# A change to a kernel

A Trainium2 kernel in raw Bass. Each change is traced through the code before it is run; then its result is given, and at the end why.

## The inputs

From the reference program:

~~~python
D_MODEL = 2048
BATCH = 1
SEQ = 256
DEPTH = 2
DEC_BATCH = 1
DEC_SEQ = 64
PAST_LEN = 512
CHUNK = 64
QBLOCK = 128
HEAD_DIM = 64
MIX_WIDTH = D_MODEL
GROUP_WIDTH = MIX_WIDTH // 4
A_HEADS = GROUP_WIDTH // HEAD_DIM
A_KV_HEADS = 2
A_WINDOW = 128
A_WIN_CHUNKS = A_WINDOW // CHUNK
B_HEADS = 4
B_QK_DIM = 64
B_V_DIM = GROUP_WIDTH // B_HEADS
C_HEADS = 8
C_Q_RANK = 384
C_KV_RANK = 128
C_NOPE = 64
C_ROPE = 32
C_V_DIM = GROUP_WIDTH // C_HEADS
ROPE_THETA = 10000.0
D_HEADS = 8
D_HEAD_DIM = GROUP_WIDTH // D_HEADS
D_FF = 4 * D_MODEL
PLE_DIM = 256
NORM_EPS = 1e-6
NEG = -1e30
IN_SPLITS = (A_HEADS * HEAD_DIM, A_KV_HEADS * HEAD_DIM, A_KV_HEADS * HEAD_DIM,
             B_HEADS * 2 * B_QK_DIM, B_HEADS * 2 * B_QK_DIM, B_HEADS * B_V_DIM,
             C_Q_RANK, C_KV_RANK, C_ROPE,
             D_HEADS * D_HEAD_DIM, D_HEADS * D_HEAD_DIM, D_HEADS * D_HEAD_DIM, D_HEADS)
IN_WIDTH = sum(IN_SPLITS)
kernel_name = 'hybrid_stream_encoder_step'
~~~

The reference program's inputs, by name, type and shape:

~~~text
x_prompt: float32 [1, 256, 2048]
x_sample: float32 [1, 64, 2048]
p_prompt: float32 [2, 1, 256, 256]
p_sample: float32 [2, 1, 64, 256]
cache_a_k: float32 [2, 1, 128, 2, 64]
cache_a_v: float32 [2, 1, 128, 2, 64]
cache_b_k: float32 [2, 1, 512, 4, 2, 64]
cache_b_v: float32 [2, 1, 512, 4, 128]
cache_c_kv: float32 [2, 1, 512, 128]
cache_c_krope: float32 [2, 1, 512, 32]
cache_d_k: float32 [2, 1, 512, 8, 64]
cache_d_v: float32 [2, 1, 512, 8, 64]
cache_d_logf: float32 [2, 1, 512, 8]
g_mix: float32 [2, 2048]
w_in: float32 [2, 2048, 4392]
a_gq: float32 [2, 64]
a_gk: float32 [2, 64]
a_sinks: float32 [2, 8]
b_gq: float32 [2, 64]
b_gk: float32 [2, 64]
b_lq1: float32 [2, 64]
b_lk1: float32 [2, 64]
b_lq2: float32 [2, 64]
b_lk2: float32 [2, 64]
b_gout: float32 [2, 128]
c_gcq: float32 [2, 384]
c_wq_up: float32 [2, 384, 768]
c_gckv: float32 [2, 128]
c_wkv_up: float32 [2, 128, 1024]
c_gqn: float32 [2, 64]
c_gkn: float32 [2, 64]
c_gqr: float32 [2, 32]
c_gkr: float32 [2, 32]
d_gq: float32 [2, 64]
d_gk: float32 [2, 64]
d_bf: float32 [2, 8]
w_out: float32 [2, 2048, 2048]
g_mlp: float32 [2, 2048]
w_up: float32 [2, 2048, 8192]
w_down: float32 [2, 8192, 2048]
g_ple: float32 [2, 2048]
w_ple: float32 [2, 256, 2048]
w_ple_gate: float32 [2, 2048, 2048]
~~~

## The kernel

This version passes the check below. Parts that the changes do not touch are left out, as marked.

~~~python
import concourse.bass as bass
from concourse import mybir
from contextlib import ExitStack
DM, SEQ, DSEQ, PAST, DEPTH = 2048, 256, 64, 512, 2
TOK = SEQ + DSEQ
CHUNK, WINDOW = 64, 128
HD = 64
ROPE, CQR, CKVR = 32, 384, 128
FF, PLE = 8192, 256
EPS = 1e-6
NEG = -1e30
KB = DM // 128
UK = 2
XW = 256 + 128
RING = 4
FG = FF // DM
# ... lines 17 to 30 left out
GROUPS = "AABBCCDD"
# ... lines 32 to 34 left out
ITEMS = [(j, maps, col, w) for j, g in enumerate(GROUPS) for maps, col, w in items_of(g)]
N_ITEMS = len(ITEMS)
N_MAPS = MAPS * len(GROUPS)
def build(nc, I, O):
# ... lines 39 to 42 left out
    with ctx:
# ... lines 44 to 53 left out
        def sem(name):
            return ctx.enter_context(nc.semaphore(name))
# ... lines 56 to 59 left out
        hid = sb("hid", [128, KB, TOK])
# ... lines 61 to 79 left out
        xhi = sb("xhi", [128, KB, TOK], f32r, at)
        xlo = sb("xlo", [128, KB, TOK], f32r, at + 4 * KB * TOK + 64)
# ... lines 82 to 90 left out
        gains = sb("gains", [128, 3, KB])
# ... lines 92 to 124 left out
        xsave = nc.dram_tensor("xsave", (128, KB, TOK), f32).ap()
        assert top[0] <= nc.sbuf_usable_end
        sq = prob[:, :, :].rearrange("p a b -> p (a b)")
        ps = ctx.enter_context(nc.psum_tensor("ps", [128, 8, 512], f32))
# ... lines 129 to 139 left out
        unit_used = sem("unit_used")
        bank_full = sem("bank_full")
        half_free = sem("half_free")
        wout_full = sem("wout_full")
        wout_added = sem("wout_added")
        hid_ready = sem("hid_ready")
        gained = sem("gained")
        xsplit = sem("xsplit")
# ... lines 148 to 153 stand in the diff
        rms_summed = sem("rms_summed")
        rms_ready = sem("rms_ready")
# ... lines 156 to 159 left out
        proj_copied = sem("proj_copied")
        sq_ready = sem("sq_ready")
        gate_squares = sem("gate_squares")
# ... lines 163 to 184 left out
        out_ready = sem("out_ready")
        out_copied = sem("out_copied")
        job_out = sem("job_out")
# ... lines 188 to 211 left out
        UNITS, TAIL0 = 408, 108
        TAIL = UNITS - TAIL0
        MLP0 = TAIL0 + 8
        Q_MLP, Q_PLE = MLP0 // RING, MLP0 // RING + 16 * FG
        SLOT = UNITS // RING
        CHUNKS = 44
# ... lines 218 to 223 left out
               "C": [(9, 4, 4, 256, 0), (10, 8, 2, 288, 256)]}
        CHUNK_AT = {c[0]: c for cs in WIN.values() for c in cs}
# ... lines 226 to 241 stand in the diff
            return [(no, u, t) for no, units, _, _, _ in WIN[g] for u in range(units) for t in range(3)]
        AT, OUT_AT = {}, {}
        STREAM = [(no, u) for no, u, t in pieces("A") if t == 0]
        N_UP = len(STREAM)
        N_WU = sum(c[1] for c in CHUNK_AT.values())
        _todo = pieces("B") + pieces("D") + pieces("C")
        for _j, _places in FILL.items():
# ... lines 249 to 253 left out
        for _round, _jobs in enumerate(((4, 5), (6, 7))):
            _n, _parts = 0, OUT_PARTS[_round]
            for _j in _jobs:
                for _place, _w in OUT_FILL[_j].items():
                    if (_j, _place) in LAT_AT:
                        STREAM += [("lat", 4 * LAT_AT[_j, _place] + i) for i in range(4)]
                    OUT_AT[_j, _place] = [(_round, (_n + i) // _parts, (_n + i) % _parts) for i in range(_w)]
                    STREAM += [(f"out{r}", b // OUT_UNIT[r]) for r, b, part in OUT_AT[_j, _place]
                               if part == 0 and b % OUT_UNIT[r] == 0]
                    _n += _w
            assert _n == KB * _parts
        assert len(STREAM) == TAIL0
        POS = {unit: i for i, unit in enumerate(STREAM)}
        LEAD = 3
        HALVES = {place: [POS[no, u] + LEAD for no, u, t in todo if t == 2 and POS[no, u] + LEAD < N_WU]
                  for place, todo in AT.items()}
# ... lines 270 to 273 left out
        for _j in range(len(GROUPS)):
            for _place in ("norm", "lat", "prep", "PREP", "copied", "S0", "T0", "V0", "S1", "T1", "V1",
                           "T2", "V2", "T3", "V3", "PV", "out", "OT"):
                _n += sum(t == 2 for no, u, t in AT.get((_j, _place), []))
                _n += 4 * ((_j, _place) in LAT_AT)
                _n += sum(part == OUT_PARTS[r] - 1 and b % OUT_UNIT[r] == OUT_UNIT[r] - 1
                          for r, b, part in OUT_AT.get((_j, _place), []))
                USED[_j, _place] = _n
        KEYS_AT = {j: USED[j - 1, "PREP"] + RING if j else RING for j in range(len(GROUPS))}
        VALUES_AT = {j: USED[j - 1, "PV"] + RING if j else RING for j in range(len(GROUPS))}
        STORE_AT = {g: USED[j, "PREP"] + RING for g, j in (("A", 0), ("B", 2), ("C", 4), ("D", 6))}
# ... lines 285 to 290 stand in the diff
            return 0 if no == 1 else 5
        NORM = {n: i for i, n in enumerate(["A", "B", "O2", "O3", "C", "L4", "L5", "D"])}
        N_NORM = len(NORM)
        PREP = {}
        for j, g in enumerate(GROUPS):
            PREP[j] = [("q", m) for m in range(MAPS)]
            PREP[j] += [(k, m) for m in (range(1) if g == "A" else range(MAPS)) for k in ("kc", "kn")]
            if j == 4:
                PREP["lat"] = [("cq", 0), ("cq", 1), ("cq", 2), ("ckvc", 0), ("ckvn", 0)]
        ORDER = [0, 1, 2, 3, "lat", 4, 5, 6, 7]
# ... lines 301 to 314 left out
        def transposed(it):
            b = 2 * (ITEMS[it][1][-1] % 2)
# ... lines 317 to 362 left out
        def _(sp):
            def hold(s, value):
                sp.wait_ge(s, value)
                sp.sem_inc(sp_passed, 1)
            def load(l, q4, u, dst_cols, src, tail=False):
                s = u % RING
                if tail:
                    sp.wait_ge(lo_ready, l * HL + N_WU + 4 * q4 + u + 1 - TAIL0 - RING)
# ... lines 371 to 376 left out
            def chunk(l, q4, w, rows, cols, ncol, kb):
                for u in range(KB // kb):
                    src = w[l, bass.ds(rows + u * kb * 128, kb * 128), bass.ds(cols, ncol)]
                    load(l, q4, u, kb * ncol, src.rearrange("(a p) n -> p a n", p=128), True)
            def first_loads(l):
                sp.wait_ge(half_free, l * CHUNKS + 2)
# ... lines 383 to 385 left out
                with nc.allow_non_contiguous_dma("feature-major gains"):
                    for i, name in enumerate(("g_mlp", "g_ple")):
                        sp.dma_start(gains[:, 1 + i, :], I[name][l, :].rearrange("(a p) -> p a", p=128)).then_inc(vec_loaded, 16)
                sp.dma_start(flog[:, 0:4, :], I["cache_d_logf"][l, 0, :, :].rearrange("(t p) h -> p t h", p=128))\
                    .then_inc(fc_loaded, 16)
            def load_keys(l, j):
                g, hh = GROUPS[j], j % 2
# ... lines 393 to 400 left out
                elif hh == 0:
                    sp.dma_start(kcache[:, :, 0:CKVR], I["cache_c_kv"][l, 0].rearrange("(t p) d -> p t d", p=128))\
                        .then_inc(kc_loaded, 16)
                    sp.dma_start(kcache[:, :, CKVR:CKVR + ROPE],
# ... lines 405 to 411 stand in the diff
                    src = (I["cache_b_v"][l, 0].rearrange("(t p) h d -> p t (h d)", p=128) if g == "B"
                           else I["cache_d_v"][l, 0].rearrange("(t p) h d -> p t (h d)", p=128))
# ... lines 414 to 472 left out
            with sp.Fori(0, DEPTH) as l:
                hold(job_out, l * 8 + 1)
                with nc.allow_non_contiguous_dma("feature-major gains"):
                    sp.dma_start(gains[:, 0, :], I["g_mix"][l, :].rearrange("(a p) -> p a", p=128)).then_inc(mix_loaded, 16)
                for i, (no, u) in enumerate(STREAM):
                    beside(l, i)
                    if no == "lat":
                        hh, part = u // 4, u % 4
# ... lines 481 to 514 left out
            for tile in range(2):
                sp.wait_ge(y_copied, 4 * (tile + 1))
                sp.dma_start(O["y_prompt"][0, tile * 128:(tile + 1) * 128, :],
                             hid[:, :, :].rearrange("p a b -> p (a b)")[:, tile * DM:(tile + 1) * DM]).then_inc(x_loaded, 16)
# ... lines 519 to 524 left out
        def _(pool):
            def hold(s, value):
                pool.wait_ge(s, value)
                pool.sem_inc(pool_passed, 1)
# ... lines 529 to 532 left out
            with pool.Fori(0, DEPTH) as l:
                def lower_in_place(n, cols):
                    s = n % RING
                    hold(hi_ready, l * HL + n + 1)
                    for c in range(0, cols, LO_COLS):
                        w = min(LO_COLS, cols - c)
                        last = nc.gpsimd.tensor_tensor(rlo[:, s, c:c + w], ring[:, s, c:c + w],
                                                       whi[:, s, c:c + w].bitcast(f32), ALU.subtract)
                    last.then_inc(lo_ready, 1)
# ... lines 542 to 548 stand in the diff
                    for c in range(0, 1024, LO_COLS):
                        last = nc.gpsimd.tensor_tensor(wlo[:, s, c:c + LO_COLS], ring[:, s, c:c + LO_COLS],
                                                       whi[:, s, c:c + LO_COLS].bitcast(f32), ALU.subtract)
                    last.then_inc(lo_ready, 1)
                hold(ext_ready, 4 * l + 4)
                with pool.Fori(0, TAIL // RING) as u4:
# ... lines 555 to 560 left out
        def _(pe):
            mm = nc.tensor.matmul
            def hold(s, value):
                pe.wait_ge(s, value)
                pe.sem_inc(pe_passed, 1)
# ... lines 566 to 568 left out
            def tail_unit(l, q4, u):
                hold(lo_ready, l * HL + N_WU + 4 * q4 + u + 1 - TAIL0)
                return [w[:, u % RING, :].rearrange("p (a n) -> p a n", a=UK) for w in (whi, wlo)]
            def product(out, w, k, m, x2, start, stop):
                (hi, lo), (xh, xl), cols = w, x2, slice(m * 128, (m + 1) * 128)
                mm(out, lo[:, k, cols], xh, start=start, stop=False)
# ... lines 575 to 592 left out
            def x_block(k):
                return xhi[:, k, :], xlo[:, k, :]
# ... lines 595 to 598 left out
            def transpose_embeddings(l):
                hold(ple_loaded, 32 * (l + 1))
                hold(half_free, l * CHUNKS + 4)
# ... lines 602 to 605 left out
            def rms_feature(l, p, half):
                hold(acc_ready, l * 3 + p + 1)
                mm(ps[:, 4 * half + 3, 0:TOK], ones[:, :], acc[:, 0:TOK], start=True, stop=True).then_inc(rms_summed, 1)
# ... lines 609 to 616 stand in the diff
                        hold(xsplit, l * KB + min(KB, (u + 1) * nk))
                hi, lo = (w[:, n % RING, 0:nk * ncol].rearrange("p (a n) -> p a n", a=nk) for w in (whi, rlo))
                out = ps[:, chunk_bank(no) + t, 0:ncol]
                for k in range(nk):
                    kk = u * nk + k
                    head = xw[:, kk, t * 128:(t + 1) * 128]
                    mm(out, head, lo[:, k, :], start=(kk == 0), stop=False)
                    if t < 2:
                        mm(out, xv[:, kk, t * 128:(t + 1) * 128], hi[:, k, :], start=False, stop=False)
                    last = mm(out, head, hi[:, k, :], start=False, stop=(kk == KB - 1))
                if t == 2:
                    last.then_inc(unit_used, 1)
                elif u == units - 1:
# ... lines 630 to 636 stand in the diff
                    hold(hid_copied, l * 16 + 8)
                k0, k1 = OUT_K[r]
                per_unit = OUT_UNIT[r]
                at = POS[f"out{r}", b // per_unit]
                if b % per_unit == 0 and part == 0:
                    unit(l, at)
# ... lines 643 to 649 stand in the diff
                for no, u, t in AT.get((j, place), []):
                    w_in_piece(l, no, u, t)
                for r, b, part in OUT_AT.get((j, place), []):
                    w_out_block(l, r, b, part)
            def tr(out, in_):
                return nc.tensor.transpose(out, in_, ident[0:in_.shape[0], 0:in_.shape[0]])
            def prep(l, j):
                g = GROUPS[j] if j != "lat" else None
                for i, (what, m) in enumerate(PREP[j]):
# ... lines 659 to 677 left out
            def latents(l, hh):
                hold(pad_cleared, l + 1)
                a, d = prep_waits(l, "lat", len(PREP["lat"]))
# ... lines 681 to 728 left out
            def score_map(l, q):
# ... lines 730 to 732 left out
                k0, ns = PAST - cached_keys(g), samples(g)
# ... lines 734 to 764 left out
            def weigh_values(l, it):
# ... lines 766 to 777 left out
                mm(ps[:, 4, 2 * w:3 * w], probT[:, 256:384], values(j, col, w, 6), start=False, stop=True)\
                    .then_inc(out_ready, 1)
# ... lines 780 to 927 left out
        def prep_target(j, what, m, b):
# ... lines 929 to 939 left out
            k0 = PAST - cached_keys(GROUPS[j])
            return kT[0:K, m, k0:PAST], ps[0:K, b, k0:PAST]
# ... lines 942 to 944 left out
        def _(act):
            A = nc.scalar.activation
            def halves(l, units):
                for n in units:
                    s = n % RING
                    _, _, nk, ncol, _ = CHUNK_AT[STREAM[n][0]]
                    act.wait_ge(raw_loaded[s], 16 * (l * SLOT + n // RING + 1))
                    act.wait_ge(unit_used, l * UNITS + n + 1)
                    A(whi[:, s, 0:nk * ncol], ring[:, s, 0:nk * ncol], ACT.Copy).then_inc(hi_ready, 1)
            def gain_pass(l):
                halves(l, (0,))
                act.wait_ge(half_free, l * CHUNKS + 2)
                for b in range(KB):
                    A(xw[:, b, 0:TOK], x[:, b, :], ACT.Copy, scale=gains[:, 0, b:b + 1]).then_inc(gained, 1)
                    if b in (2, 5, 8):
                        halves(l, (b // 3 + 1,))
            def upper_halves(l, n, slots=range(RING)):
                for s in slots:
# ... lines 963 to 968 stand in the diff
                    A(t1[:, b % 2, :], t0[:, b % 2, :], ACT.Sigmoid).then_inc(sig_ready, 1)
            def rms_root(l, n, src, dst):
                act.wait_ge(rms_summed, l * N_RMS + n + 1)
                A(dst, src, ACT.Sqrt, bias=eps[:, 0:1], scale=1.0 / DM).then_inc(rms_ready, 1)
            def norm_squares(name):
                for (src, t, h, w, _), dst in zip(norm_views(name), sq_views(name)):
                    last = A(dst, src, ACT.Square)
                last.then_inc(sq_ready, 1)
            def norm_root(l, name):
                act.wait_ge(ssq_ready, l * N_NORM + NORM[name] + 1)
                spans = {}
                for _, t, h, w, o in norm_views(name):
                    lo, hi = spans.get(w, (o, o))
                    spans[w] = (min(lo, o), max(hi, o + t * h))
                for w, (lo, hi) in spans.items():
                    last = A(root[:, lo:hi], ssq[:, lo:hi], ACT.Sqrt, bias=eps[:, 0:1], scale=1.0 / w)
                last.then_inc(root_ready, 1)
            def norm(l, name, beside=()):
                norm_squares(name)
                halves(l, beside)
                norm_root(l, name)
            def latent_copies(l, hh):
                for i in range(0, 7, 2):
                    if i < 6:
                        act.wait_ge(lat_full, l * 16 + 8 * hh + 2 + i + 1)
                    else:
                        act.wait_ge(unit_used, l * UNITS + POS["lat", 4 * hh + 3] + 1 + RING)
# ... lines 996 to 1001 left out
            def ahead_of(l, j, i):
                if (j, i) == (4, 0):
                    norm_root(l, "L5")
                if (j, i) == (4, 1):
                    act.wait_ge(fz_ready, 2 * l + 1)
                    A(fsm[:, 2, :], fsm[:, 1, :], ACT.Exp, scale=-1.0).then_inc(fz_act, 1)
# ... lines 1008 to 1013 left out
            def prep(l, j):
                for i in range(0, len(PREP[j]), 2):
# ... lines 1016 to 1018 left out
                    A(dst, src, ACT.Copy).then_inc(prep_copied[0], 1)
            def exps(l, j, it, maps):
                g = GROUPS[j]
                for m in maps:
# ... lines 1023 to 1025 left out
                    if it >= 2:
                        act.wait_ge(probsT_ready, l * N_ITEMS + it - 1)
# ... lines 1028 to 1034 left out
            def attention(l, j):
# ... lines 1036 to 1039 left out
                for i, it in enumerate(its):
# ... lines 1041 to 1048 left out
                    act.wait_ge(probsT_ready, l * N_ITEMS + it + 1)
                    if it:
                        act.wait_ge(out_ready, l * N_ITEMS + it)
                    _, sample = transposed(it)
                    A(probT[:, 384:384 + nb * 64], sample[:, 0:nb * 64], ACT.Copy)
                    A(probT[0:DSEQ, 384 + nb * 64:448 + nb * 64], sample[0:DSEQ, nb * 64:nb * 64 + 64], ACT.Copy)\
                        .then_inc(probT_copied[0], 1)
                    if GROUPS[j] != "B":
                        exps(l, j, it + 1, following)
                    halves(l, HALVES.get((j, f"V{i}"), ()))
                    if GROUPS[j] == "B":
                        exps(l, j, it + 1, following[1:2])
                    ahead_of(l, j, i)
                if GROUPS[j] == "B":
                    act.wait_ge(out_copied, l * N_ITEMS + its[-1] + 1)
                    norm(l, f"O{j}")
                halves(l, HALVES.get((j, "out"), ()))
                if j == len(GROUPS) - 1:
                    upper_halves(l, TAIL0 // RING, (0, 1))
                for fb in range(2):
                    act.wait_ge(oT_full, l * 16 + 2 * j + fb + 1)
                    dst = hhi if GROUPS[j] == "D" else hid
                    A(dst[:, 2 * j + fb, :], ps[:, 4 - fb, 0:TOK], ACT.Copy).then_inc(hid_copied, 1)
            act.wait_ge(cleared, 1)
            with act.Fori(0, DEPTH) as l:
                act.wait_ge(mix_loaded, 16 * (l + 1))
                gain_pass(l)
                for q in range(4):
                    halves(l, (4 + q,))
                    A(plout[:, 4 * q:4 * q + 4, :], x[:, 4 * q:4 * q + 4, :], ACT.Square).then_inc(first_squared, 1)
# ... lines 1079 to 1118 stand in the diff
                        sigmoids(l, c)
                sigmoids(l, 3)
        @block.vector
        def _(dve):
# ... lines 1123 to 1125 left out
            def done(ins):
                count[0] += 1
                ins.then_inc(step, 1)
                dve.wait_ge(step, here[0] + count[0])
            here = [None]
            def mul(out, a, b):
                return V.tensor_tensor(out, a, b, ALU.mult)
            def add(out, a, b):
                return V.tensor_tensor(out, a, b, ALU.add)
            def first_split(l):
                dve.wait_ge(mix_loaded, 16 * (l + 1))
                for b in range(KB):
                    dve.wait_ge(gained, l * KB + b + 1)
                    g, head = gains[:, 0, b:b + 1], xw[:, b, :].bitcast(f32)
                    V.scalar_tensor_tensor(out=xv[:, b, :], in0=x[:, b, 0:256], scalar=g, in1=head[:, 0:256],
                                           op0=ALU.mult, op1=ALU.subtract)
                    V.scalar_tensor_tensor(out=xw[:, b, TOK:XW], in0=x[:, b, 256:TOK], scalar=g, in1=head[:, 256:TOK],
                                           op0=ALU.mult, op1=ALU.subtract).then_inc(xsplit, 1)
            def split_heads(l, j):
                for fb in range(2):
                    dve.wait_ge(hid_copied, l * 16 + 2 * j + fb + 1)
                    V.tensor_tensor(hlast[:, 2 * (j - 6) + fb, :], ps[:, 4 - fb, 0:TOK], hhi[:, 2 * j + fb, :].bitcast(f32),
                                    ALU.subtract).then_inc(split_ready, 1)
            def add_blocks(sq16):
                for n in (8, 4, 2):
                    done(add(sq16[:, 0:n, :], sq16[:, 0:n, :], sq16[:, n:2 * n, :]))
                return add(acc[:, 0:TOK], sq16[:, 0, :], sq16[:, 1, :])
            def first_squares(l):
                dve.wait_ge(first_squared, (l + 1) * 4)
                done(add_blocks(plout))
                V.tensor_copy(acc[:, TOK:], acc[:, 256:TOK]).then_inc(acc_ready, 1)
            def squares_pass(l, chunks):
# ... lines 1158 to 1172 stand in the diff
                if no == WIN["B"][0][0]:
                    dve.wait_ge(x_saved, 64 * (l + 1))
                if no == WIN["C"][0][0]:
                    dve.wait_ge(stored["A"], 16 * N_STORED["A"] * (l + 1))
                for t in range(3):
                    if t < 2:
                        dve.wait_ge(proj_full, l * 2 * N_WIN + 2 * no + t + 1)
                    else:
                        dve.wait_ge(unit_used, l * UNITS + POS[no, units - 1] + 1 + RING)
                    if no == 0 and t == 0:
                        dve.wait_ge(rms_ready, l * N_RMS + 1)
# ... lines 1184 to 1197 stand in the diff
                        dve.wait_ge(x_back[b // 4], 16 * (l + 1))
                    if b % OUT_UNIT[r] < OUT_UNIT[r] - 1:
# ... lines 1200 to 1206 stand in the diff
                    last = V.tensor_reduce(ssq[:, o:o + t * h], s, X, ALU.add)
                last.then_inc(ssq_ready, 1)
            def norm_scale(l, name):
                tot = sum(t * h for _, t, h, _, _ in norm_views(name))
                dve.wait_ge(root_ready, l * N_NORM + NORM[name] + 1)
                done(V.reciprocal(rstd[:, 0:tot], root[:, 0:tot]))
                for view, t, h, w, o in norm_views(name):
                    r = rstd[:, o:o + t * h].rearrange("p (t h) -> p t h", t=t).unsqueeze(3).broadcast_to([128, t, h, w])
                    last = mul(view, view, r)
                done(last)
            def norm(l, name):
                norm_sums(l, name)
                norm_scale(l, name)
# ... lines 1220 to 1223 left out
            def rope(x1, x2, c, s, a, b):
                mul(a, x2, s)
                done(mul(b, x1, s))
                mul(x1, x1, c)
                done(mul(x2, x2, c))
                V.tensor_tensor(x1, x1, a, ALU.subtract)
                return add(x2, x2, b)
            def latent_copies(l, hh):
                for t in range(3):
                    if t < 2:
                        dve.wait_ge(lat_full, l * 16 + 8 * hh + t + 1)
                    else:
                        dve.wait_ge(unit_used, l * UNITS + POS["lat", 4 * hh + 2] + 1 + RING)
# ... lines 1237 to 1244 left out
            def latent_gains():
                gain(kext[:, :, :, 0:HD], v("c_gkn"), 7, MAPS, HD)
                done(gain(qext[:, :, :, :], vec[:, VOFF["c_gqn"]:VOFF["c_gqn"] + CEXT], 3, MAPS, CEXT))
# ... lines 1248 to 1260 left out
                    .then_inc(ext_ready, 1)
            def forget_rows():
# ... lines 1263 to 1269 stand in the diff
                V.tensor_tensor(az, az, z, ALU.max).then_inc(fz_ready, 1)
            def forget_log_input(l):
                z, az, e, u, d, ln, r = forget_rows()
                dve.wait_ge(fz_act, 2 * l + 1)
                done(V.tensor_scalar(u, e, 1.0, None, ALU.add))
                V.tensor_scalar(d, u, 1.0, 1e-30, ALU.subtract, ALU.add).then_inc(fz_ready, 1)
            def forget_log(l):
                z, az, e, u, d, ln, r = forget_rows()
                dve.wait_ge(fz_act, 2 * l + 2)
                done(V.reciprocal(r, d))
                done(V.tensor_scalar(ln, ln, 1e-30, None, ALU.add))
                done(mul(r, r, ln))
                done(mul(r, r, e))
                zt, rt = z.rearrange("p (t h) -> p t h", t=3), r.rearrange("p (t h) -> p t h", t=3)
                for o, i, n in ((5, 0, 2), (4, 2, 1)):
                    last = V.scalar_tensor_tensor(out=flog[:, o:o + n, :], in0=zt[:, i:i + n, :], scalar=0.0,
                                                  in1=rt[:, i:i + n, :], op0=ALU.min, op1=ALU.subtract)
                last.then_inc(flog_ready, 1)
            def forget_keys(l, j):
# ... lines 1289 to 1291 left out
                sel = slice(hh * 4, hh * 4 + 4)
# ... lines 1293 to 1329 left out
            def prep(l, j):
# ... lines 1331 to 1335 left out
            def bias_and_max(l, j, maps):
                g, hh = GROUPS[j], j % 2
                for m in maps:
# ... lines 1339 to 1357 left out
                    if g == "A":
                        sink = v("a_sinks")[:, q:q + 1].broadcast_to([128, 3])
                        done(V.tensor_tensor(mx[:, q, :], mx[:, q, :], sink, ALU.max))
                        V.tensor_tensor(es[:, q, :], sink, mx[:, q, :], ALU.subtract).then_inc(sink_ready, 1)
                    V.tensor_scalar(sm[:, q, :], mx[:, q, :], -scale_of(g), None, ALU.mult).then_inc(shift_ready, 1)
            def attention(l, j):
# ... lines 1364 to 1369 left out
                for i, it in enumerate(its):
# ... lines 1371 to 1391 left out
                    dve.wait_ge(probsT_ready, l * N_ITEMS + it + 1)
                    if it:
                        dve.wait_ge(out_ready, l * N_ITEMS + it)
# ... lines 1395 to 1398 left out
                    dve.wait_ge(out_ready, l * N_ITEMS + it + 1)
# ... lines 1400 to 1412 left out
                if g == "B":
                    norm(l, f"O{j}")
                    gain(otok[:, :, :].rearrange("p t (h d) -> p t h d", d=128), v("b_gout"), 3, 2, 128).then_inc(job_out, 1)
                else:
                    V.tensor_copy(otmp[:, 0, 1:2], otok[:, 0, 0:1]).then_inc(job_out, 1)
                filled(l, j, "out")
            def block_done(l, n0, no, m, units=8):
                if m < 3:
                    dve.wait_ge(bank_full, l * 3 * CHUNKS + 3 * no + m + 1)
                else:
                    dve.wait_ge(unit_used, l * UNITS + n0 + units + RING)
            def add_chunk(l, n0, no, half, blk, units=8):
# ... lines 1425 to 1429 left out
                last.then_inc(half_free, 1)
            V.memset(ps[:, :, :], 0.0).then_inc(x_copied, 1)
            dve.sem_inc(job_out, 1)
# ... lines 1433 to 1438 left out
            last.then_inc(half_free, 2)
            dve.wait_ge(half_free, 2)
            with dve.Fori(0, DEPTH) as l:
# ... lines 1442 to 1448 left out
                V.tensor_scalar(v("a_sinks"), v("a_sinks"), HD ** 0.5, None, ALU.mult)
                V.tensor_scalar(v("b_gout"), v("b_gout"), vec[:, VOFF["lam_init"] + 1:VOFF["lam_init"] + 2], None, ALU.mult)
                mul(otmp[:, 0, 0:HD], v("b_lq1"), v("b_lk1"))
                done(mul(otmp[:, 0, HD:2 * HD], v("b_lq2"), v("b_lk2")))
                V.tensor_reduce(lam[:, 0:2], otmp[:, 0, 0:2 * HD].rearrange("p (a d) -> p a d", a=2), X, ALU.add)\
                    .then_inc(lam_in, 1)
                norm(l, "A")
                gain(heads("A", 0, 512), v("a_gq"), 3, 8, HD)
                gain(heads("A", 512, 640), v("a_gk"), 3, 2, HD).then_inc(group_ready, 1)
                for j, g in enumerate(GROUPS):
                    if j == 2:
                        dve.wait_ge(lam_exp, l + 1)
                        done(V.tensor_tensor(lam[:, 4:5], lam[:, 2:3], lam[:, 3:4], ALU.subtract))
                        done(add(lam[:, 5:6], lam[:, 4:5], vec[:, VOFF["lam_init"]:VOFF["lam_init"] + 1]))
                        norm(l, "B")
                        gain(heads("B", 0, 512), v("b_gq"), 3, 8, HD)
                        gain(heads("B", 512, 1024), v("b_gk"), 3, 8, HD).then_inc(group_ready, 1)
                    if j == 4:
                        norm(l, "C")
                        mul(proj_ac[:, :, 0:512], proj_ac[:, :, 0:512],
                            vec[:, VOFF["c_gcq"]:VOFF["c_gcq"] + 512].unsqueeze(1).broadcast_to([128, 3, 512]))
                        done(mul(proj_ac[:, :, 512:544], proj_ac[:, :, 512:544],
                                 v("c_gkr").unsqueeze(1).broadcast_to([128, 3, ROPE])))
                        a = otmp[:, 0, 0:48].rearrange("p (t n) -> p t n", t=3)
                        b = otmp[:, 0, 48:96].rearrange("p (t n) -> p t n", t=3)
                        rope(proj_ac[:, :, 512:528], proj_ac[:, :, 528:544], cos, sin, a, b).then_inc(group_ready, 1)
# ... lines 1475 to 1484 stand in the diff
                    if j == 7:
                        dve.wait_ge(stored["C"], 16 * N_STORED["C"] * (l + 1))
                        split_heads(l, 6)
                    prep(l, j)
                    filled(l, j, "prep")
# ... lines 1490 to 1493 left out
                for c in range(4):
                    if c == 2:
                        dve.wait_ge(pleT_full, l + 1)
                        done(V.tensor_copy(pleh[:, :, :], ps[:, 4:6, 0:TOK]))
                        V.tensor_tensor(plel[:, :, :], ps[:, 4:6, 0:TOK], pleh[:, :, :].bitcast(f32), ALU.subtract)\
# ... lines 1499 to 1505 stand in the diff
                    V.reciprocal(rfeat[:, :], rroot[:, :]).then_inc(inv_ready, 1)
                    dve.wait_ge(inv_ready, l * (FG + 1) + g + 1)
                    for c in range(4):
                        for m in range(4):
                            block_done(l, MLP0 + 64 * g + 8 * c, 4 + 8 * g + c, m)
                            ins = V.scalar_tensor_tensor(out=t0[:, m % 2, :], in0=ps[:, 4 * (c % 2) + m, 0:TOK], scalar=0.0,
                                                         in1=rfeat[:, :], op0=ALU.max, op1=ALU.mult)
                            if m < 3:
                                done(ins)
                            else:
                                ins.then_inc(half_free, 1)
                                dve.wait_ge(half_free, l * CHUNKS + 2 + 4 + 8 * g + c + 1)
                            mul(hhi[:, 4 * c + m, :], t0[:, m % 2, :], t0[:, m % 2, :])
                            done(mul(t1[:, m % 2, :], t0[:, m % 2, :], t0[:, m % 2, :]))
                            V.tensor_tensor(hlo[:, 4 * c + m, :], t1[:, m % 2, :], hhi[:, 4 * c + m, :].bitcast(f32),
                                            ALU.subtract).then_inc(hid_ready, 1)
                    for c in range(4):
                        add_chunk(l, MLP0 + 32 + 64 * g + 8 * c, 8 + 8 * g + c, c % 2, 4 * c)
                gain_blocks = 0
                for c in range(4):
# ... lines 1526 to 1528 left out
                    last.then_inc(half_free, 1)
                    if c == 0:
# ... lines 1531 to 1537 stand in the diff
                dve.wait_ge(rms_ready, l * N_RMS + N_RMS)
                V.reciprocal(rfeat[:, :], rroot[:, :]).then_inc(inv_ready, 1)
                dve.wait_ge(inv_ready, (l + 1) * (FG + 1))
                def finish(b):
                    dve.wait_ge(sig_ready, l * 16 + b + 1)
                    done(mul(plout[:, b, :], t1[:, b % 2, :], plout[:, b, :]))
                    last = add(x[:, b, :], x[:, b, :], plout[:, b, :])
                    if b % 4 == 3:
                        last.then_inc(half_free, 1)
                for b in range(KB):
# ... lines 1548 to 1554 left out
                finish(KB - 1)
                V.memset(lam[:, 7:8], 0.0).then_inc(step, STEPS - count[0])
                dve.wait_ge(half_free, (l + 1) * CHUNKS + 2)
            hflat = hid[:, :, :].rearrange("p a b -> p (a b)")
# ... lines 1559 to 1601 left out
    arrays, I, O = {}, {}, {}
# ... lines 1603 to 1605 left out
        I[name] = nc.dram_tensor(f"in_{name}", a.shape, mybir.dt.from_np(a.dtype), kind="ExternalInput").ap()
# ... lines 1607 to 1611 left out
~~~

## The check

Each version is built for the chip and then run in the instruction-level simulator with its race detector on. The run must end, and the outputs must be finite and agree with the reference within bounds. A version can fail by a data race, a semaphore race, a deadlock, NaN or inf, wrong values, a read of memory that it has not written, or a refusal by the build. The simulator fills memory that was never written with NaN and refuses most reads of bytes that still belong to an earlier tile.

## Change 1, to the kernel above

~~~diff
--- before.py
+++ after.py
@@ -148,6 +148,7 @@
         x_saved = sem("x_saved")
         x_back = [sem(f"x_back{i}") for i in range(4)]
         split_ready = sem("split_ready")
+        x_upper = sem("x_upper")
         hi_ready = sem("hi_ready")
         lo_ready = sem("lo_ready")
         acc_ready = sem("acc_ready")
@@ -226,16 +227,16 @@
         GROUP_OF = {c[0]: g for g, cs in WIN.items() for c in cs}
         N_WIN = len(CHUNK_AT)
         DONE_A, DONE_B, DONE_D, DONE_C = 2, 5, 9, 11
-        FILL = {0: {"prep": 7, "copied": 1, "T0": 9, "T1": 7, "T2": 10, "V2": 1, "T3": 9, "V3": 1, "out": 3},
+        FILL = {0: {"prep": 10, "copied": 1, "T0": 6, "T1": 7, "T2": 10, "V2": 1, "T3": 9, "V3": 1, "out": 3},
                 1: {"prep": 3, "copied": 1, "T0": 8, "T1": 11, "V1": 1, "T2": 10, "V2": 1, "T3": 9, "V3": 1, "out": 3},
-                2: {"prep": 8, "copied": 1, "S0": 3, "T0": 12, "V0": 2, "T1": 10, "out": 8},
-                3: {"prep": 10, "copied": 1, "S0": 5, "T0": 12, "T1": 14, "V1": 2, "out": 8}}
+                2: {"prep": 11, "copied": 1, "S0": 3, "T0": 9, "V0": 2, "T1": 9, "V1": 1, "out": 8},
+                3: {"prep": 10, "copied": 1, "S0": 5, "T0": 10, "V0": 2, "T1": 14, "V1": 2, "out": 8}}
         OUT_K = [(0, 8), (8, 12)]
         OUT_PARTS = (2, 1)
         OUT_UNIT = (1, 2)
         LAT_AT = {(4, "lat"): 0, (4, "T0"): 1}
-        OUT_FILL = {4: {"norm": 4, "lat": 6, "T0": 2, "T1": 2, "T2": 2, "T3": 2},
-                    5: {"copied": 2, "T0": 3, "T1": 3, "T2": 3, "T3": 3},
+        OUT_FILL = {4: {"norm": 4, "lat": 8, "T0": 2, "T1": 2, "T2": 2, "T3": 1, "out": 1},
+                    5: {"copied": 2, "T0": 2, "T1": 2, "T2": 2, "T3": 2, "out": 2},
                     6: {"norm": 4, "prep": 1, "T0": 1, "T1": 1, "T2": 1, "T3": 1},
                     7: {"prep": 1, "T0": 2, "T1": 2, "T2": 1, "T3": 1}}
         def pieces(g):
@@ -285,6 +286,7 @@
         SAVE_AT = N_UP
         BACK_AT = USED[3, "OT"] + RING
         assert max(KEYS_AT.values()) < TAIL0 + RING and max(VALUES_AT.values()) < TAIL0 + RING
+        JOB_END = [1 + max(i for i, it in enumerate(ITEMS) if it[0] == j) for j in range(len(GROUPS))]
         def out_bank(b):
             return 5 + b % 3
         def chunk_bank(no):
@@ -405,7 +407,10 @@
                                  I["cache_c_krope"][l, 0].rearrange("(t p) d -> p t d", p=128)).then_inc(kc_loaded, 16)
             def load_values(l, j):
                 g, hh = GROUPS[j], j % 2
-                hold(job_out, l * 8 + j + 1)
+                if j:
+                    hold(out_ready, l * N_ITEMS + JOB_END[j - 1])
+                else:
+                    hold(job_out, l * 8 + 1)
                 if g == "A":
                     sp.dma_start(vtok[:, 3, 0:HD], I["cache_a_v"][l, 0, :, hh, :]).then_inc(vc_loaded, 16)
                 elif g in "BD":
@@ -542,7 +547,7 @@
                 for n in range(N_WU):
                     _, _, nk, ncol, _ = CHUNK_AT[STREAM[n][0]]
                     lower_in_place(n, nk * ncol)
-                hold(proj_copied, (l + 1) * N_WIN)
+                hold(proj_copied, 3 * (l + 1) * N_WIN)
                 nc.gpsimd.memset(cqT_pad, 0.0).then_inc(pad_cleared, 1)
                 def lower_half(u4, s):
                     hold(hi_ready, l * HL + N_WU + RING * u4 + s + 1)
@@ -609,8 +614,8 @@
             def w_in_piece(l, no, u, t):
                 _, units, nk, ncol, _ = CHUNK_AT[no]
                 n = POS[no, u]
-                if (u, t) == (0, 0) and no > 1:
-                    hold(proj_copied, l * N_WIN + (1 if no == 2 else no))
+                if u == 0 and no > 1:
+                    hold(proj_copied, 3 * (l * N_WIN + (0 if no == 2 else no - 1)) + t + 1)
                 if t == 0:
                     hold(lo_ready, l * HL + n + 1)
                     if no == 0:
@@ -630,7 +635,7 @@
                     last.then_inc(proj_full, 1)
             def w_out_block(l, r, b, part):
                 if part == 0 and b < 3 and r == 0:
-                    hold(proj_copied, (l + 1) * N_WIN)
+                    hold(proj_copied, 3 * ((l + 1) * N_WIN - 1) + b + 1)
                 elif part == 0:
                     hold(wout_added, l * 2 * KB + r * KB + b - 2)
                 if (r, b, part) == (0, 0, 1):
@@ -643,7 +648,7 @@
                 w = ring[:, at % RING, :].rearrange("p (a n) -> p a n", a=k1 - k0)
                 c = b % per_unit * 128
                 for k in range(k0 + 4 * part, k0 + 4 * part + 4):
-                    last = mm(ps[:, out_bank(b), 0:TOK], w[:, k - k0, c:c + 128], hid[:, k, :], start=(k == k0), stop=(k == k1 - 1))
+                    last = mm(ps[:, out_bank(r * KB + b), 0:TOK], w[:, k - k0, c:c + 128], hid[:, k, :], start=(k == k0), stop=(k == k1 - 1))
                 if part == OUT_PARTS[r] - 1:
                     last.then_inc(unit_used if b % per_unit == per_unit - 1 else wout_full, 1)
             def fill(l, j, place):
@@ -963,6 +968,9 @@
                     act.wait_ge(raw_loaded[s], 16 * (l * SLOT + n + 1))
                     act.wait_ge(unit_used, l * UNITS + RING * n + s + 1)
                     A(whi[:, s, :], ring[:, s, :], ACT.Copy).then_inc(hi_ready, 1)
+            def x_uppers(p, b0):
+                for b in range(b0, b0 + 4):
+                    A(xhi[:, b, :], x[:, b, :], ACT.Copy, scale=gains[:, p, b:b + 1]).then_inc(x_upper, 1)
             def sigmoids(l, c):
                 for b in range(4 * c, 4 * c + 4):
                     act.wait_ge(sig_in, l * 16 + b + 1)
@@ -1079,40 +1087,46 @@
                 halves(l, range(8, 11))
                 rms_root(l, 0, ps[:, 3, 0:3], rroot[:, 0:3])
                 halves(l, range(11, N_UP + LEAD))
-                act.wait_ge(proj_copied, l * N_WIN + DONE_A)
-                norm(l, "A")
+                act.wait_ge(proj_copied, 3 * (l * N_WIN + DONE_A))
+                norm(l, "A", HALVES[0, "prep"][0:1])
                 for j, g in enumerate(GROUPS):
                     if j == 2:
                         act.wait_ge(lam_in, l + 1)
                         A(lam[:, 2:4], lam[:, 0:2], ACT.Exp).then_inc(lam_exp, 1)
-                        act.wait_ge(proj_copied, l * N_WIN + DONE_B)
+                        act.wait_ge(proj_copied, 3 * (l * N_WIN + DONE_B))
                         norm(l, "B", HALVES[2, "prep"][0:1])
                         halves(l, HALVES[2, "prep"][1:])
                     if j == 4:
-                        act.wait_ge(proj_copied, l * N_WIN + DONE_C)
+                        act.wait_ge(proj_copied, 3 * (l * N_WIN + DONE_C))
                         norm(l, "C")
                         prep(l, "lat")
                         latent_copies(l, 0)
                         norm(l, "L4")
-                    if j in (0, 1, 3):
+                    if j == 0:
+                        halves(l, HALVES[j, "prep"][1:])
+                    if j in (1, 3):
                         halves(l, HALVES[j, "prep"])
                     prep(l, j)
                     attention(l, j)
                 upper_halves(l, TAIL0 // RING, (2, 3))
-                upper_halves(l, TAIL0 // RING + 1)
+                for c in range(4):
+                    upper_halves(l, TAIL0 // RING + 1 + c // 2, (2 * (c % 2), 2 * (c % 2) + 1))
+                    act.wait_ge(half_free, l * CHUNKS + 2 + c + 1)
+                    x_uppers(1, 4 * c)
                 with act.Fori(0, FG) as g:
-                    with act.Fori(0, 3) as i:
+                    with act.Fori(1, 3) as i:
                         upper_halves(l, Q_MLP + 16 * g + i)
                     rms_root(l, 1 + g, ps[:, 7, 0:TOK], rroot[:, :])
-                    with act.Fori(3, 16) as i:
+                    with act.Fori(3, 17) as i:
                         upper_halves(l, Q_MLP + 16 * g + i)
-                upper_halves(l, Q_PLE)
                 act.wait_ge(half_free, l * CHUNKS + 2 + 4 + 8 * FG)
-                for b in range(0, KB, 4):
-                    A(hid[:, b:b + 4, :], x[:, b:b + 4, :], ACT.Square).then_inc(gate_squares, 1)
-                for i in range(1, 9):
+                for s in range(RING):
+                    x_uppers(2, 4 * s)
+                    upper_halves(l, Q_PLE + 1, (s,))
+                    A(hid[:, 4 * s:4 * s + 4, :], x[:, 4 * s:4 * s + 4, :], ACT.Square).then_inc(gate_squares, 1)
+                for i in range(2, 9):
                     upper_halves(l, Q_PLE + i)
-                    if i and i % 2 == 1 and i > 2:
+                    if i % 2 == 1:
                         c = (i - 3) // 2
                         if c == 0:
                             rms_root(l, 1 + FG, ps[:, 7, 0:TOK], rroot[:, :])
@@ -1158,15 +1172,11 @@
                 dve.wait_ge(half_free, l * CHUNKS + 2 + chunks)
                 done(mul(hid[:, :, :], x[:, :, :], x[:, :, :]))
                 add_blocks(hid).then_inc(acc_ready, 1)
-            def split_blocks(p, b0, b1):
-                for b in range(b0, b1, 2):
-                    for i in range(2):
-                        last = V.tensor_scalar(xhi[:, b + i, :], x[:, b + i, :], gains[:, p, b + i:b + i + 1], None, ALU.mult)
-                    done(last)
-                    for i in range(2):
-                        V.scalar_tensor_tensor(out=xlo[:, b + i, :], in0=x[:, b + i, :], scalar=gains[:, p, b + i:b + i + 1],
-                                               in1=xhi[:, b + i, :].bitcast(f32), op0=ALU.mult, op1=ALU.subtract)\
-                            .then_inc(split_ready, 1)
+            def split_blocks(l, p, b0, b1):
+                for b in range(b0, b1):
+                    dve.wait_ge(x_upper, l * 2 * KB + KB * (p - 1) + b + 1)
+                    V.scalar_tensor_tensor(out=xlo[:, b, :], in0=x[:, b, :], scalar=gains[:, p, b:b + 1],
+                                           in1=xhi[:, b, :].bitcast(f32), op0=ALU.mult, op1=ALU.subtract).then_inc(split_ready, 1)
             def copy_chunk(l, no):
                 _, units, nk, ncol, c0 = CHUNK_AT[no]
                 g = GROUP_OF[no]
@@ -1184,14 +1194,16 @@
                         done(V.reciprocal(rtok[:, :], rroot[:, 0:3]))
                     dst, src = proj(g)[:, t, c0:c0 + ncol], ps[:, chunk_bank(no) + t, 0:ncol]
                     last = V.tensor_scalar(dst, src, rtok[:, t:t + 1], None, ALU.mult)
+                    if t < 2:
+                        last.then_inc(proj_copied, 1)
                 done(last)
                 V.scalar_tensor_tensor(out=dst[0:DSEQ, :], in0=src[DSEQ:128, :], scalar=rtok[0:DSEQ, 2:3], in1=dst[0:DSEQ, :],
                                        op0=ALU.mult, op1=ALU.add).then_inc(proj_copied, 1)
-            def filled(l, j, place):
+            def filled(l, j, place, which=slice(None)):
                 for no, u, t in AT.get((j, place), []):
                     if t == 2 and u == CHUNK_AT[no][1] - 1:
                         copy_chunk(l, no)
-                for r, b, part in OUT_AT.get((j, place), []):
+                for r, b, part in OUT_AT.get((j, place), [])[which]:
                     if part < OUT_PARTS[r] - 1:
                         continue
                     if r == 0 and b % 4 == 0:
@@ -1200,7 +1212,7 @@
                         dve.wait_ge(wout_full, l * KB // 2 + b // 2 + 1)
                     else:
                         dve.wait_ge(unit_used, l * UNITS + POS[f"out{r}", b // OUT_UNIT[r]] + 1 + RING)
-                    add(x[:, b, :], ps[:, out_bank(b), 0:TOK], x[:, b, :]).then_inc(wout_added, 1)
+                    add(x[:, b, :], ps[:, out_bank(r * KB + b), 0:TOK], x[:, b, :]).then_inc(wout_added, 1)
             def norm_sums(l, name):
                 dve.wait_ge(sq_ready, l * N_NORM + NORM[name] + 1)
                 for (_, t, h, w, o), s in zip(norm_views(name), sq_views(name)):
@@ -1263,7 +1275,7 @@
                 return [fsm[:, i, :] for i in range(7)]
             def forget_input(l):
                 z, az, e, u, d, ln, r = forget_rows()
-                dve.wait_ge(proj_copied, l * N_WIN + DONE_D)
+                dve.wait_ge(proj_copied, 3 * (l * N_WIN + DONE_D))
                 done(add(z.rearrange("p (t h) -> p t h", t=3), proj_d[:, :, 1536:1544],
                          v("d_bf").unsqueeze(1).broadcast_to([128, 3, 8])))
                 done(V.tensor_scalar(az, z, -1.0, None, ALU.mult))
@@ -1475,10 +1487,12 @@
                         prep(l, "lat")
                         filled(l, j, "norm")
                         latent_copies(l, 0)
-                        norm(l, "L4")
+                        norm_sums(l, "L4")
+                        filled(l, j, "lat", slice(0, 2))
+                        norm_scale(l, "L4")
                         latent_gains()
                         latent_keys(l, 4)
-                        filled(l, j, "lat")
+                        filled(l, j, "lat", slice(2, None))
                     if j == 6:
                         forget_keys(l, 6)
                         filled(l, j, "norm")
@@ -1499,7 +1513,7 @@
                             .then_inc(pleT_copied, 1)
                     add_chunk(l, TAIL0 + 2 * c, c, c % 2, 4 * c, units=2)
                     dve.wait_ge(half_free, l * CHUNKS + 2 + c + 1)
-                    split_blocks(1, 4 * c, 4 * c + 4)
+                    split_blocks(l, 1, 4 * c, 4 * c + 4)
                 squares_pass(l, 4)
                 for g in range(FG):
                     dve.wait_ge(rms_ready, l * N_RMS + g + 2)
@@ -1531,7 +1545,7 @@
                         dve.wait_ge(half_free, l * CHUNKS + 2 + 4 + 8 * FG)
                     if c:
                         n = 2 if c < 3 else KB - 4
-                        split_blocks(2, gain_blocks, gain_blocks + n)
+                        split_blocks(l, 2, gain_blocks, gain_blocks + n)
                         gain_blocks += n
                 dve.wait_ge(gate_squares, (l + 1) * 4)
                 add_blocks(hid).then_inc(acc_ready, 1)
~~~

### Trace

1. The hunks in order.
 - Semaphore `x_upper` is added.
 - `FILL` and `OUT_FILL` are redistributed.
 - `JOB_END` is added. `load_values` waits on `out_ready` instead of `job_out` for j>0.
 - `proj_copied` counts three per chunk. Pool, PE, ACT and DVE waits are rescaled, banks 5-7 and 0-2.
 - `out_bank` takes `r * KB + b` on PE and DVE.
 - ACT gains `x_uppers`, writing `xhi`. Its tail half-copies are rescheduled, and norm A gets one half-copy inside it.
 - `split_blocks` on DVE writes only `xlo`.
 - `filled` takes a slice, and the L4 norm is split around it.

2. Piece totals. Job 0: 10+1+6+7+10+1+9+1+3=48, as before. Job 2: 11+1+3+9+2+9+1+8=44, as before. Job 3: 10+1+5+10+2+14+2+8=52, as before. `OUT_FILL` jobs 4 and 5: 20+12=32=KB*2. Both asserts on these lengths hold.

3. Does a chunk now finish where DVE would not copy it? Widths of 512 give 8 units, so B chunks end at pieces 24, 48, 72. B and D together end at 192-36=156, which is job 3 at S0 (140+16), unchanged. Chunk 9 ends at 168: formerly T0 of job 3, now V0. Chunk 2+2 (piece 72) already ended at V1 of job 1 (48+3+1+8+11+1), so copies at V places exist there. The DVE call for V0 of a B job is in omitted lines; the printed ACT loop treats every `V{i}` alike.

4. `proj_copied`: for t=0,1 `last.then_inc(proj_copied, 1)`, and the third increment sits on the final `scalar_tensor_tensor`. `done(last)` touches only the t=2 instruction, so no increment doubles. PE for no=2 waits 3*l*11+t+1, meaning tile t of chunk 0, the previous owner of bank 5+t. For no=3 it waits 6+t+1, chunk 2's tile t. For no=10 it waits 27+t+1. The final-tile increment comes after both reads of bank 7. Each `start` matmul goes to a bank whose reader has finished, and neighbouring banks are different, so the Trainium skill's PSUM collision rule is not met.

5. First output blocks: `3*((l+1)*11-1)+b+1` for b=0,1,2 matches chunk 10's tile in bank 5+b. ACT waits 3*2, 3*5, 3*11, forget 3*9, Pool 33: whole chunks. Any other use of `proj_copied` is in omitted lines.

6. Output banks. Let N=16r+b. The wait is N-2 additions, so blocks 0..N-3 are done. With bank 5+N%3 the previous owner is N-3: covered. N=16 goes to bank 6; block 15 stays in bank 5, block 13 was in 6, and 14 additions cover it. N=31 goes to bank 6 after 28. DVE reads the same expression. The wait guarding the tail's use of banks 4-7 is omitted, but a whole-count wait would be indifferent to the permutation.

7. Could the larger "lat" fill of job 4 deadlock? Norm does blocks 0,1; lat does 2..5. PE's block 5 waits 3 additions, so block 2 must be added. DVE adds it via `slice(0, 2)` after `norm_sums`, which needs ACT's squares and thus PE's latents. `STREAM` puts the four lat units before the output units, so latents precede the fill. DVE's later keys work and blocks 3..5 follow. Closed. Block 9 straddles T3 and "out" in bank 5; the value matmuls printed use bank 4. DVE skips part 0 and adds at "out". Job 5's last block 15 waits 13 additions, available by T2.

8. `load_values`: may `vtok` be overwritten early? `JOB_END[j-1]` is one past the last item of job j-1, and `out_ready` rises once per item on its last matmul. The Trainium skill's TensorE page states matmuls complete in program order, so every value read has finished. Can SP stall? `VALUES_AT` is `USED[j-1,"PV"]+RING`; all units PE needs to reach that matmul have smaller indices. The wait is also no later than the old one.

9. Norm A's half-copy: the first prep unit is N_UP, so n=N_UP+3 and its wait is for unit N_UP-1, used before chunk 1 can be copied. The preceding half-copy was N_UP+2: order kept. The A stores begin at N_UP+3+4, after this load, so SP does not wait there for norm A. The remainder `[1:]` runs once for job 0, and jobs 1 and 3 are whole.

10. ACT tail schedule. TAIL0=108: groups 28 and 29 are copied as 112-113, 114-115, 116-117, 118-119. These need units 108-109, 110-111, 112-113, 114-115 used, i.e. chunks 0,1,2,3. ACT then waits `half_free` +c+1. At c=2 PE needs halves 112-113 from c=0: present. DVE's split of c=0 needs ACT's c=0 only. No cycle.

11. MLP loops: Q_MLP=29 is done already. Each g does 1,2, root, 3..16; i=16 is the next g's group 0, or Q_PLE=93 at the end. Same sequence as before, nothing skipped or doubled. Then 94 in the s loop and 95..101; 408/4=102 groups.

12. PLE phase: unit 376+s needs 372+s used. DVE c=1 splits blocks 0,1, c=2 blocks 2,3, c=3 blocks 4..15. PE chunk 2 needs DVE c=0, chunk 3 needs DVE c=1, and each `half_free` precedes the split. ACT reaches s=3 after unit 374 is used, which does not need DVE's c=3 split. So DVE's wait for `x_upper` 17..32 is met.

13. `xhi` written by ACT: who used these bytes before? At p=1 ACT waits `half_free` from DVE, so it follows all that ordered DVE's former write. At p=2 it waits for all MLP additions, after the last PE reads of `xhi`. Gains blocks 1,2 arrive on `vec_loaded`, which DVE's split already depended on and which reaches ACT through `half_free`. After the p=2 wait x is not changed until `finish`. PE's `split_ready` follows DVE's read of `xhi`, which follows `x_upper`. Counts: 32 a layer, wait 32l+16(p-1)+b+1. The f32r output by ACT Copy with a scale pointer matches `gain_pass`.

14. Removed `done` calls: 16 fewer steps, and the closing increment `STEPS - count[0]` pads the difference. The read after write on `xhi` is now covered by `x_upper`.

15. Forecast: no fault follows from the printed lines. The riskiest new access is ACT writing `xhi` for p=2 while PE and DVE are in the PLE stage; `act.wait_ge(half_free, l * CHUNKS + 2 + 4 + 8 * FG)` closes it. Residual risk lies in omitted waits on banks 5-7 and the V0 copy.

Verdict before the run: it passes the check (chance of passing: 82 in 100).

### Result

The version passed the check. It also gave the right result on a Trainium2 chip.

## Why change 1 passed

A near version failed with a data race:

~~~text
PsumBankConflict: PSUM bank conflict (core 0): PE WRITE(ps) and the earlier DVE READ(ps) both use PSUM bank 5, partitions 0-31, and nothing orders them: the earlier instruction is DVE instruction #538 and engine PE is only synchronized with DVE instructions through #537.
Prior Instruction I-15314 : DVE TensorTensor wait:S[unit_used]>=R[DVE_tmp_15311] out=[dt.float32@x_49_set+4800:[[5120, 128], [1, 320]]] in=[dt.float32@ps_set+2560:[[4096, 128], [1, 320]], dt.float32@x_49_set+4800:[[5120, 128], [1, 320]]] op=AluOpType.add  update:S[wout_added]++1
[cut]
~~~

From that version to this one:

~~~diff
--- before.py
+++ after.py
@@ -649,5 +649,5 @@
                 c = b % per_unit * 128
                 for k in range(k0 + 4 * part, k0 + 4 * part + 4):
-                    last = mm(ps[:, out_bank(b), 0:TOK], w[:, k - k0, c:c + 128], hid[:, k, :], start=(k == k0), stop=(k == k1 - 1))
+                    last = mm(ps[:, out_bank(r * KB + b), 0:TOK], w[:, k - k0, c:c + 128], hid[:, k, :], start=(k == k0), stop=(k == k1 - 1))
                 if part == OUT_PARTS[r] - 1:
                     last.then_inc(unit_used if b % per_unit == per_unit - 1 else wout_full, 1)
@@ -1213,5 +1213,5 @@
                     else:
                         dve.wait_ge(unit_used, l * UNITS + POS[f"out{r}", b // OUT_UNIT[r]] + 1 + RING)
-                    add(x[:, b, :], ps[:, out_bank(b), 0:TOK], x[:, b, :]).then_inc(wout_added, 1)
+                    add(x[:, b, :], ps[:, out_bank(r * KB + b), 0:TOK], x[:, b, :]).then_inc(wout_added, 1)
             def norm_sums(l, name):
                 dve.wait_ge(sq_ready, l * N_NORM + NORM[name] + 1)
~~~

The easiest place to break is the turn from output round 0 to round 1. `w_out_block` waits for `l * 2 * KB + r * KB + b - 2` additions, which covers a bank's previous owner only if banks rotate every three blocks.

With `out_bank(r * KB + b)`, round 1's first block is number 16 in bank 6. Its previous owner is block 13, and the wait for 14 additions covers it. Block 15 may still be read in bank 5.

The near version used `out_bank(b)`, so round 1's first block returned to bank 5 after the same 14 additions. The message names DVE's add with `ps_set+2560` (5*512, bank 5) and `x_49_set+4800` (15*320, block 15). PE was synchronized only through #537, and the add is #538.

The kernel before the change also had `out_bank(b)`. Its `OUT_FILL` added block 15 at job 5's `T3`, ahead of the `job_out` increment and of later DVE signals that PE likely waits on (some of those lines are left out). The change moves it to `"out"`, after `job_out`, so only the rotation protects it.

The deciding rule is the message's: two engines on one PSUM bank and partitions must be ordered. The PSUM page says the same per bank and quadrant.

The trace in hindsight. The forecast was right. Step 6 decided it: block 16 goes to bank 6, whose owner 13 is covered by 14 additions, while block 15 stays in bank 5.

Step 7 is false in "`STREAM` puts the four lat units before the output units": `"norm"` comes first in `OUT_FILL[4]`, so the units of blocks 0 and 1 precede them; only those of the `"lat"` place and later follow.

Steps 3, 5, 6 and 12 rested partly on left-out lines: chunk shapes, the V0 copy, other users of banks 4 to 7, and the gate chunks. The pass settles those doubts for the simulator; the chip's right result shows no harm there.

To carry over. When work on rotating PSUM banks moves to a later place, recount the bank and the wait across the boundary between rounds: a wait that lags by two blocks protects a three-bank rotation only if the block number does not restart out of phase.
